# A change to a kernel

A Trainium2 kernel in raw Bass. Each change is traced through the code before it is run; then its result is given, and at the end why.

## The inputs

From the reference program:

~~~python
D_MODEL = 1024
BATCH = 1
SEQ = 256
DEPTH = 2
N_MIXERS = 2
N_RG_LAYERS = (DEPTH + 1) // 2
N_NSA_LAYERS = DEPTH // 2
RMS_EPS = 1e-6
D_FF = 4 * D_MODEL
D_RNN = D_MODEL
RG_BLOCKS = 4
RG_BLOCK_W = D_RNN // RG_BLOCKS
CONV_W = 4
RG_C = 8.0
N_HEADS = 16
HEAD_DIM = D_MODEL // N_HEADS
N_KV_GROUPS = 4
HEADS_PER_GROUP = N_HEADS // N_KV_GROUPS
CMP_LEN = 32
CMP_STRIDE = 16
CMP_RATIO = CMP_LEN // CMP_STRIDE
SLC_LEN = 64
N_SELECT = 16
WINDOW = 512
Q_BLOCK = 128
Q_COLS = N_HEADS * HEAD_DIM
KV_COLS = N_KV_GROUPS * HEAD_DIM
GATE_COLS = 3 * N_HEADS
NSA_IN_COLS = Q_COLS + 6 * KV_COLS + GATE_COLS
ALIBI_MAX = 8.0
NEG_INF = -1e30
FORCE_BONUS = 1e4
CHUNK = 64
N_A = DEPTH // 2
N_B = DEPTH - N_A
ALPHA = (2.0 * DEPTH) ** 0.25
BETA = (8.0 * DEPTH) ** -0.25
A_HEAD_DIM = 64
A_HEADS = D_MODEL // A_HEAD_DIM
LORA_W = 64
LORA_A = 64
LORA_G = 128
GN_EPS = 64e-5
B_HEAD_DIM = 64
B_HEADS = D_MODEL // (2 * B_HEAD_DIM)
SUBLN_EPS = 1e-5
REL_BUCKETS = 32
REL_MAX_DIST = 128
def setup_inputs(seed=0):
    out = dict(first_inputs(seed))
    for name, value in second_inputs(seed + 1).items():
        if name != "x":
            out[name + "_2"] = value
    return out
def setup_inputs(seed=0):
    import zlib
    import numpy as np
    out = dict(_drawn_inputs(seed))
    spreads = {}
    factors = {'norm_mix': 4.052,
     'norm_final': 2.861,
     'rg_b_a': 8.0,
     'rg_b_x': 8.0,
     'nsa_b_gate': 51.377,
     'nsa_pe_k': 60.474,
     'nsa_pe_v': 39.862,
     'a_w1_2': 5.345,
     'a_w2_2': 5.247,
     'a_a0_2': 6.697,
     'a_lnx_g_2': 16.612,
     'a_lnx_b_2': 44.118,
     'b_lam_2': 3.976,
     'b_subln_g_2': 5.523,
     'norm_ffn': 3.864}
    for name, (base, spread) in spreads.items():
        noise = np.random.default_rng([zlib.crc32(name.encode()), seed]).standard_normal(out[name].shape)
        drawn = base * np.exp(spread * noise) if base else spread * noise
        out[name] = __import__('jax').numpy.asarray(drawn.astype(out[name].dtype))
    for name, factor in factors.items():
        out[name] = (out[name] * factor).astype(out[name].dtype)
    return out
~~~

## The kernel

This version passes the check below. Parts that the changes do not touch are left out, as marked.

~~~python
import math
from contextlib import ExitStack
import concourse.bass as bass
import numpy as np
from concourse import mybir
P = 128
D = 1024
T = 256
NC = D // P
FF = 4 * D
TILE = 4096
RING = 4
# ... lines 13 to 20 left out
DH = 64
CMP_LEN, CMP_STRIDE = 32, 16
NCMP = T // CMP_STRIDE - 1
CH = 64
NT = T // CH
LEVELS = 6
KAPPA = math.exp(-0.5)
# ... lines 28 to 37 stand in the diff
TILE_AT = {name: TILE_ORDER.index(name) for name in dict.fromkeys(TILE_ORDER)}
PARAM_COLS = [("norm_mix0", 8), ("norm_mix1", 8), ("norm_ffn0", 8), ("norm_ffn1", 8), ("norm_final", 8),
              ("conv_w", 32), ("conv_b", 8), ("b_a", 8), ("b_x", 8), ("lam", 8),
              ("w_gate", 8 * 48), ("b_gate", 48), ("pe", 2 * CMP_LEN), ("w2", 2 * DH),
              ("mu", 48), ("w0", 8), ("a0", 8), ("k_k", 8), ("k_a", 8), ("r_k", 8), ("lnx_g", 8), ("lnx_b", 8),
              ("da_lam", 4), ("subln_g", 1), ("rel_bias", 8), ("ln_g", 32), ("ln_b", 32)]
PARAM_AT, NPARAM = {}, 0
for _n, _w in PARAM_COLS:
    PARAM_AT[_n] = (NPARAM, _w)
# ... lines 47 to 51 left out
for _n, _w in CONST_COLS:
    CONST_AT[_n] = (NCONST, _w)
    NCONST += _w
def slope(h):
    return 2.0 ** (-8.0 * (h + 1) / HEADS)
TURN, NTURN = {}, 0
def _turns(name, n):
# ... lines 59 to 67 stand in the diff
        _turns(("score", _u), 2)
    if 1 <= _u <= 16:
# ... lines 70 to 72 left out
for _n, _w in [("nsa_o", 4), ("rms3", 1), ("rms4", 1),
               ("w_k", 4), ("w_h", 1), ("a_h", 1), ("w_z", 4), ("a_z", 4), ("kk", 4), ("g_h", 1), ("g_z", 4),
               ("w_r", 4), ("w_v", 4), ("bonus", 4), ("vt", 4), ("gram_b", 8), ("gram_l", 4), ("bt", 4),
# ... lines 76 to 82 left out
for _n, _w in [("gn_m", 4), ("gn_v", 4), ("rw_o", 4), ("ln0", 2), ("ln1", 2),
               ("da_q", 4), ("da_k", 4), ("da_v", 4), ("bias", 6)]:
# ... lines 85 to 93 left out
for _n, _w in [("subln", 4), ("da_o", 4), ("ln2", 2), ("ln3", 2)]:
    _turns(_n, _w)
def build(nc, weights, params, consts, t5, x_in, out):
# ... lines 97 to 103 left out
    with ctx:
# ... lines 105 to 118 left out
        psum = ctx.enter_context(nc.psum_tensor("psum", [P, 8, 512], f32))
# ... lines 120 to 125 left out
        RG_Y, RG_XC, RG_R, RG_I, RG_A, RG_U, RG_HY = 3, 4, 5, 6, 7, 8, 9
        rg_xp = work[:, 10:12, :].rearrange("p a f -> p (a f)")[:, 0:NC * (T + 3)].rearrange("p (c t) -> p c t", c=NC)
        NSA_Q, NSA_O = 2, 10
        nsa_k = work[:, 3, 0:1024].rearrange("p (b c t) -> p b c t", b=2, c=2)
        nsa_v = work[:, 3, 1024:2048].rearrange("p (k b g d) -> p k b g d", k=2, b=2, g=4)
        c_in = work[:, 5, 0:1024].rearrange("p (v c t) -> p v c t", v=2, c=2)
# ... lines 132 to 134 left out
        c_pT = work[:, 7, 1024:2048].rearrange("p (h c t) -> p h c t", h=2, c=2)
        nsa_s = work[:, 8, :].rearrange("p (u q b k) -> p u q b k", u=2, q=2, b=2)
        nsa_pT = work[:, 9, 0:1536].rearrange("p (u b t) -> p u b t", u=2, b=2)
        c_v = small[:, 0:256].rearrange("p (h c d) -> p h c d", h=2, c=2)
        c_hid = small[:, 256:256 + 4 * NCMP].rearrange("p (v n) -> p v n", v=2)
        c_k = small[:, 320:320 + 2 * NCMP]
# ... lines 141 to 143 left out
        SM_LAM, SM_SP = 564, 568
        RW_K, RW_B, RW_SIG, RW_LC, RW_G, RW_R, RW_V, RW_KK, RW_P, RW_TMP = 2, 3, 4, 5, 6, 7, 8, 9, 12, 13
        RW_T1, RW_LM, RW_X, RW_VT, RW_BT, RW_KT = 2, 3, 4, 5, 7, 9
        RW_YO, RW_TMP2, RW_RSTD = 2, 3, 12
# ... lines 148 to 158 left out
        DA_Q, DA_K, DA_O, DA_SQ, DA_RSTD = 2, 3, 9, 10, 11
# ... lines 160 to 167 left out
        def sig(name):
            if name not in sems:
                sems[name] = ctx.enter_context(nc.semaphore(name))
            return sems[name]
# ... lines 172 to 179 left out
        def col(name, i=0, n=1):
            at, w = PARAM_AT[name]
            return par[:, at + i:at + i + n]
# ... lines 183 to 185 left out
        def buf(i, n=1):
            return work[:, i:i + n, :].rearrange("p a f -> p (a f)")
        def chunks(i):
            return work[:, i, :].rearrange("p (c t) -> p c t", c=NC)
        def view(ap, pattern):
            return bass.AP(ap.tensor, ap.offset, [list(ap.ap[0])] + [list(d) for d in pattern])
        def bank(q, n=512):
            return psum[:, q % 8, 0:n]
        def bank2(q, a=2):
            return psum[:, q % 8, :].rearrange("p (a t) -> p a t", a=a)
        def read_out(eng, q):
            eng.wait_ge(bank_taken[q % 8], q // 8 + 1)
# ... lines 198 to 202 left out
            def done(self, ins, name):
                self.n[name] = self.n.get(name, 0) + 1
                self.last = name
                ins.then_inc(sig(name), 1)
            def taken(self, ins, q):
                self.last = f"bank_taken{q % 8}"
                self.n[self.last] = q // 8 + 1
                ins.then_inc(bank_taken[q % 8], 1)
            def settle(self):
                self.eng.wait_ge(sig(self.last), self.n[self.last])
        block = ctx.enter_context(nc.Block())
        @block.sync
        def _(sp):
            sp.dma_start(x[:, :, :], x_in).then_inc(x_loaded, 16)
            sp.dma_start(par[:, :], params).then_inc(params_in, 16)
            sp.dma_start(con[:, :], consts).then_inc(sig("consts_in"), 16)
            sp.dma_start(t5_onehot, t5).then_inc(sig("t5_in"), 16)
            for n in range(RING):
                sp.dma_start(ring[:, n, :], weights[n, :, :]).then_inc(slot_full[n], 16)
            with sp.Fori(1, NTILES // RING) as turn:
# ... lines 223 to 229 stand in the diff
        def _(pe):
            mm = nc.tensor.matmul
            def open_bank(q):
                if q >= 8:
                    pe.wait_ge(bank_taken[q % 8], q // 8)
# ... lines 235 to 256 stand in the diff
                        last.then_inc(bank_filled, 1)
                last.then_inc(slot_used[n % RING], 1)
                add_nothing(bank(q + 1)[:, T:T + 1]).then_inc(bank_filled, 1)
# ... lines 260 to 262 left out
            def project_tokens(name, q, src):
# ... lines 264 to 279 left out
            def mlp(layer, q):
# ... lines 281 to 285 left out
                with pe.Fori(0, FBLOCKS) as i:
                    for m in range(4):
                        for k in range(NC):
                            if m == 0 and k % 2 == 0:
                                pe.wait_ge(sig("weights_split"), i * 8 + (splits0 + k // 2 + 1))
                                pe.wait_ge(sig("acts_split"), 4 * layer + k // 2 + 1)
# ... lines 292 to 294 left out
                    for m in range(4):
                        pe.wait_ge(sig("weights_split"), i * 8 + (splits0 + 4 + m + 1))
                        pe.wait_ge(sig("up_split"), i * 4 + (32 * layer + m + 1))
                        for o in range(NC):
# ... lines 299 to 304 stand in the diff
            pe.wait_ge(sig("zeroed"), 1)
# ... lines 306 to 315 stand in the diff
                for g in range(2):
                    q = TURN["rg_gates"] + 2 * blk + g
                    open_bank(q)
                    for m in range(2):
                        for k in range(2):
                            at = ((g * 4 + blk) * 2 + k) * 256 + m * P
                            last = mm(bank2(q)[:, m, :], w[:, at:at + P], chunks(RG_XC)[:, 2 * blk + k, :],
                                      start=(k == 0), stop=(k == 1))
                    if (blk, g) != (3, 1):
# ... lines 325 to 341 stand in the diff
            for kv in range(2):
                pe.wait_ge(sig("c_blocks"), kv + 1)
                for l in range(CMP_LEN):
                    for hf in range(2):
                        last = mm(psum[half(hf), q % 8, kv * 32:kv * 32 + 2 * NCMP],
                                  w[half(hf), (kv * CMP_LEN + l) * DH:(kv * CMP_LEN + l + 1) * DH],
                                  c_blocks[half(hf), kv, l, :], start=(l == 0), stop=(l == CMP_LEN - 1))
            last.then_inc(slot_used[TILE_AT["nsa_w1"] % RING], 1)
            add_nothing(bank(q)[:, 32:33]).then_inc(bank_filled, 1)
            q = TURN["gate"]
            open_bank(q)
            for th in range(2):
                for k in range(NC):
# ... lines 355 to 362 stand in the diff
            for hf in range(2):
                last = mm(psum[half(hf), q % 8, 0:2 * NCMP], col("w2", 0, DH)[half(hf), :],
                          c_hid[half(hf), 0, :], start=True, stop=True)
            last.then_inc(bank_filled, 1)
            for hf in range(2):
                q = TURN["c_v"] + hf
                open_bank(q)
                for c in range(2):
                    for i in range(4):
                        last = mm(psum[32 * i:32 * i + NCMP, q % 8, c * DH:c * DH + DH],
# ... lines 373 to 378 stand in the diff
                q = TURN["c_score"] + hf
                open_bank(q)
                for th in range(2):
                    for j in range(8):
                        at = (th * 8 + j) * 16
# ... lines 384 to 390 stand in the diff
                q = TURN["c_pT"] + hf
# ... lines 392 to 446 left out
            read_out(pe, TURN[("pv", 7)])
            project("nsa_o0", TURN["nsa_o"], chunks(NSA_O))
# ... lines 449 to 457 stand in the diff
                              start=(k == 0), stop=(k == NC - 1))
                last.then_inc(bank_filled, 1)
            def lora_down(q0, w, at, rows, hid, hid_turn, last_of_tile=False):
                read_out(pe, hid_turn)
                for m in range(NC):
# ... lines 463 to 465 left out
                    last = mm(bank2(q)[:, m % 2, :], w[rows, at + m * P:at + m * P + P], hid,
# ... lines 467 to 472 left out
            def head_sums(q0, src, ready=None, counts=None):
                for i in range(4):
                    q = q0 + i
                    if ready:
                        pe.wait_ge(sig(ready), counts[i])
                    open_bank(q)
                    mm(bank(q), cst("mean_head"), src[:, i * 512:i * 512 + 512],
                       start=True, stop=True).then_inc(bank_filled, 1)
            def per_unit(q, c0, fn, width):
                open_bank(q)
                for c in range(c0, c0 + 512 // (NT * width)):
                    for tc in range(NT):
                        for hf in range(2):
                            at = ((c - c0) * NT + tc) * width
                            lhsT, rhs = fn(half(hf), c, tc)
# ... lines 488 to 494 stand in the diff
            lora_up(TURN["a_h"], w, 512, 64, slice(64, 128), mixes[0], 3)
            lora_down(TURN["w_z"], w, 2048, slice(0, 64), lora_h[0:64, 0, :], TURN["w_h"])
            lora_down(TURN["a_z"], w, 2048, slice(64, 128), lora_h[64:128, 0, :], TURN["a_h"])
# ... lines 498 to 506 stand in the diff
                return lambda hf, c, tc: (src[hf, c, tc * CH:tc * CH + CH], cst("diag")[hf, :])
            read_out(pe, TURN["w_v"] + 3)
            for i in range(4):
                per_unit(TURN["vt"] + i, 2 * i, swap(chunks(RW_V)), CH)
# ... lines 511 to 547 left out
            for tc in range(NT):
# ... lines 549 to 562 left out
                read_out(pe, q)
                heads(q + 1, [lambda hf, c: (rw_y[hf, c, tc, :], rw_g[hf, c, :])])
                read_out(pe, q + 1)
# ... lines 566 to 570 left out
                                  lambda hf, c: (units(RW_KT)[hf, c, tc, :], units(RW_VT)[hf, c, tc, :])])
# ... lines 572 to 588 stand in the diff
            project_tokens("da_v0", TURN["da_v"], x)
# ... lines 590 to 596 left out
            read_out(pe, TURN["da_v"] + 3)
# ... lines 598 to 624 left out
            for i in range(4):
                q = TURN["subln"] + i
                pe.wait_ge(sig("da_sq"), i + 1)
# ... lines 628 to 640 stand in the diff
            done, settle = own.done, own.settle
            A = nc.scalar.activation
            def filled(q):
# ... lines 644 to 657 stand in the diff
                def split(i, j, quarter):
# ... lines 659 to 661 left out
                    f = slice(1024 * quarter, 1024 * quarter + 1024)
                    A(w_split[:, j % 2, 0, f], ring[:, n % RING, f], ACT.Copy).then_inc(sig("weights_high"), 1)
                split_acts(layer, src)
                with act.Fori(0, FBLOCKS // 2) as i:
                    for b in range(2):
                        for quarter in range(4):
                            split(i, 2 * b, quarter)
                        for m in range(4):
                            if m == 0:
                                act.wait_ge(sig("down_done"), i * 2 + ((FBLOCKS + 1) * layer + b + 1))
# ... lines 672 to 676 left out
                            A(up_split[:, 0, m, :], up_sq[:, m, :], ACT.Copy).then_inc(sig("up_high"), 1)
            q = TURN["tv"]
            filled(q)
            taken(A(tv_rows[0:8, :], psum[0:8, q % 8, 0:384], ACT.Copy), q)
            act.wait_ge(x_loaded, 16)
            square_norm()
            act.wait_ge(sig("sp_abs"), 1)
            done(A(small[:, SM_SP:SM_SP + 8], small[:, SM_SP:SM_SP + 8], ACT.Exp, scale=-1.0), "sp_exp")
            root_norm(1)
            act.wait_ge(sig("conv_padded"), 1)
            for i in range(4):
# ... lines 688 to 697 stand in the diff
                    filled(q)
                    for m in range(2):
                        c = 2 * blk + m
                        ins = A(chunks(dst)[:, c, :], bank2(q)[:, m, :], ACT.Sigmoid, bias=col(bias, c))
# ... lines 702 to 704 left out
            for i in range(2):
                for c in range(4 * i, 4 * i + 4):
                    A(chunks(RG_A)[:, c, :], chunks(RG_R)[:, c, :], ACT.Exp, scale=small[:, SM_SP + 16 + c:SM_SP + 17 + c])
                    ins = A(chunks(RG_U)[:, c, :], chunks(RG_R)[:, c, :], ACT.Tanh,
                            scale=small[:, SM_SP + 8 + c:SM_SP + 9 + c])
                done(ins, "rg_decay")
            for i in range(2):
# ... lines 712 to 749 stand in the diff
                taken(A(nsa_v[:, i, :, :, :].rearrange("p b g d -> p (b g d)"), bank(q), ACT.Copy), q)
            for i in range(2):
                q = TURN["c_pT"] + i
                filled(q)
                taken(A(c_pT[:, i, :, :].rearrange("p c t -> p (c t)"), bank(q), ACT.Copy), q)
            for u in range(17):
# ... lines 756 to 764 left out
                if u >= 1:
# ... lines 766 to 771 left out
                    for br in range(2):
# ... lines 773 to 784 stand in the diff
                filled(q)
                taken(A(chunks(RW_K)[:, 2 * i:2 * i + 2, :], bank2(q), ACT.Copy), q)
# ... lines 787 to 791 left out
            taken(A(lora_h[64:128, 0, :], psum[64:128, q % 8, 0:T], ACT.Copy), q)
# ... lines 793 to 839 left out
            for tc in range(NT):
# ... lines 841 to 846 left out
                taken(A(chunks(RW_YO)[:, :, tc * CH:tc * CH + CH],
                       bank(q + 2).rearrange("p (c i) -> p c i", c=NC), ACT.Copy), q + 2)
            for i in range(4):
                s = slice(i * 512, i * 512 + 512)
                read_out(act, TURN["gn_m"] + i)
                done(A(buf(RW_TMP2)[:, s], buf(RW_YO)[:, s], ACT.Square), "gn_sq")
            for i in range(4):
                s = slice(i * 512, i * 512 + 512)
# ... lines 855 to 862 stand in the diff
            layer_norm(2)
            for i in range(4):
                q = TURN["da_q"] + i
                filled(q)
                taken(A(chunks(DA_Q)[:, 2 * i:2 * i + 2, :], bank2(q), ACT.Copy, scale=DH ** -0.5), q)
            for i in range(4):
                q = TURN["da_k"] + i
                filled(q)
                taken(A(chunks(DA_K)[:, 2 * i:2 * i + 2, :], bank2(q), ACT.Copy), q)
# ... lines 872 to 907 left out
        def _(dve):
# ... lines 909 to 911 left out
            def filled(q):
                dve.wait_ge(bank_filled, q + 1)
            def step(ins):
                done(ins, "vector_step")
            def recip_norm(q, eps):
                filled(q)
                taken(V.tensor_scalar(stat[:, 0, 0:T], bank(q, T), eps, None, ALU.add), q)
                settle()
                done(V.reciprocal(stat[:, 0, 0:T], stat[:, 0, 0:T]), "norm_recip")
            def rms_norm(q, n, g, dst):
                recip_norm(q, RMS_EPS)
                dve.wait_ge(sig("norm_rstd"), n)
# ... lines 924 to 934 stand in the diff
                    step(V.scalar_tensor_tensor(x[:, c, :], x[:, c, :], col("ln_g", (n - 1) * 8 + c),
                                                stat[:, 0, 0:T], ALU.mult, ALU.mult))
                settle()
# ... lines 938 to 944 stand in the diff
                    filled(q)
                    xs = x[:, 2 * i:2 * i + 2, :]
                    if scale is None:
                        taken(V.tensor_tensor(xs, xs, bank2(q), ALU.add), q)
                    else:
                        taken(V.scalar_tensor_tensor(xs, xs, scale, bank2(q), ALU.mult, ALU.add), q)
            def mlp(layer, scale=None):
                n0 = TILE_AT[f"mlp{layer}"]
                src = h if scale is None else x
                def split(i, j, quarter):
                    n = n0 + j
                    dve.wait_ge(sig("weights_high"), i * 16 + (64 * layer + 4 * j + quarter + 1))
                    f = slice(1024 * quarter, 1024 * quarter + 1024)
                    V.tensor_tensor(w_split[:, j % 2, 1, f], ring[:, n % RING, f],
                                    w_split[:, j % 2, 0, f].bitcast(f32),
                                    ALU.subtract).then_inc(sig("weights_split"), 1)
                    if quarter == 3:
                        V.memset(small[:, 639:640], 0.0).then_inc(slot_used[n % RING], 1)
                for k in range(4):
                    dve.wait_ge(sig("acts_high"), 4 * layer + k + 1)
# ... lines 965 to 967 left out
                with dve.Fori(0, FBLOCKS // 2) as i:
                    for b in range(2):
                        for quarter in range(4):
                            split(i, 2 * b, quarter)
                        for m in range(4):
# ... lines 973 to 978 left out
                            V.tensor_tensor(up_split[:, 1, m, :], up_sq[:, m, :], up_split[:, 0, m, :].bitcast(f32),
                                            ALU.subtract).then_inc(sig("up_split"), 1)
                dve.wait_ge(sig("down_done"), (FBLOCKS + 1) * (layer + 1))
                for b in range(4):
                    xs, acc = x[:, 2 * b:2 * b + 2, :], psum[:, b, :].rearrange("p (a t) -> p a t", a=2)
                    if scale is None:
# ... lines 985 to 991 stand in the diff
            dve.wait_ge(x_loaded, 16)
            sp, sp8, nsp8 = (small[:, SM_SP + 8 * i:SM_SP + 8 * i + 8] for i in range(3))
            s1, s2, s3, s4 = (small[:, SM_SP + 24 + 8 * i:SM_SP + 32 + 8 * i] for i in range(4))
            step(V.tensor_scalar(s4, col("lam", 0, 8), -1.0, None, ALU.mult))
            settle()
            done(V.tensor_tensor(sp, col("lam", 0, 8), s4, ALU.max), "sp_abs")
            dve.wait_ge(sig("sp_exp"), 1)
            step(V.tensor_scalar(s1, sp, 2.0, None, ALU.add))
# ... lines 1000 to 1042 left out
            for i in range(2):
                s = slice(i * 1024, i * 1024 + 1024)
# ... lines 1045 to 1047 left out
                for c in range(4 * i, 4 * i + 4):
                    ins = V.tensor_tensor_scan(chunks(RG_HY)[:, c, :], chunks(RG_A)[:, c, :], chunks(RG_U)[:, c, :],
# ... lines 1050 to 1055 stand in the diff
            dve.wait_ge(sig("tv_stored"), 16)
            mlp(0)
            lam = view(col("da_lam"), [[2, 2]])[0:64, :]
            done(V.tensor_tensor(small[0:64, SM_LAM:SM_LAM + 2], lam, view(col("da_lam", 1), [[2, 2]])[0:64, :],
                                 ALU.mult), "lam_prod")
            read_out(dve, TURN["lam"])
            nlam = small[:, SM_NLAM:SM_NLAM + 1]
            step(V.tensor_tensor(nlam, small[:, SM_LAM + 1:SM_LAM + 2], small[:, SM_LAM:SM_LAM + 1], ALU.subtract))
# ... lines 1064 to 1067 left out
            for kv in range(2):
                read_out(dve, TURN["c_in"] + kv)
                for c in range(2):
                    src = view(c_in[:, kv, c, :], [[1, CMP_LEN], [CMP_STRIDE, NCMP]])
# ... lines 1072 to 1156 left out
            rms_norm(TURN["rms4"], 5, "norm_final", x)
            settle()
            step(V.tensor_tensor(h[:, :, 1:T], x[:, :, 0:T - 1], x[:, :, 1:T], ALU.subtract))
            step(V.tensor_scalar(h[:, :, 0:1], x[:, :, 0:1], -1.0, None, ALU.mult))
            settle()
            def mix(i, dst):
# ... lines 1163 to 1169 stand in the diff
            mix(4, 0)
            filled(TURN["w_h"])
            mix(5, 1)
            read_out(dve, TURN["w_k"] + 3)
            for c in range(NC):
                ins = V.tensor_scalar(chunks(RW_KK)[:, c, :], chunks(RW_K)[:, c, :], col("k_k", c), None, ALU.mult)
# ... lines 1176 to 1277 left out
            for i in range(4):
                q = TURN["gn_m"] + i
                filled(q)
                y = buf(RW_YO)[:, 512 * i:512 * i + 512]
                taken(V.tensor_tensor(y, y, bank(q), ALU.subtract), q)
            for i in range(4):
                q = TURN["gn_v"] + i
                filled(q)
                r = buf(RW_RSTD)[:, 512 * i:512 * i + 512]
                taken(V.tensor_scalar(r, bank(q), GN_EPS, None, ALU.add), q)
                settle()
# ... lines 1289 to 1305 stand in the diff
            layer_norm(TURN["ln1"], 2)
            for i in range(6):
# ... lines 1308 to 1365 left out
        def _(pool):
# ... lines 1367 to 1381 left out
            for l in range(1, LEVELS):
                if l > 1:
                    pool.wait_ge(bank_filled, TURN[("inv_t", l - 1)] + 4)
# ... lines 1385 to 1391 stand in the diff
def _tiles(w):
    return [w[:, i * 512:i * 512 + 512].reshape(8, P, 512).transpose(1, 0, 2).reshape(P, TILE)
            for i in range(w.shape[1] // 512)]
def _down(w):
    return [w[i * 512:i * 512 + 512].reshape(4, P, D).transpose(1, 0, 2).reshape(P, TILE)
            for i in range(w.shape[0] // 512)]
def _mlp(up, down):
    return [t for pair in zip(_tiles(up), _down(down)) for t in pair]
# ... lines 1400 to 1407 left out
def _consts():
# ... lines 1409 to 1439 left out
    return np.concatenate([np.asarray(c[name], np.float32).reshape(P, w) for name, w in CONST_COLS], 1), t5
# ... lines 1441 to 1449 stand in the diff
    kv = [w[:, D + b * 256:D + b * 256 + 256] for b in range(6)]
# ... lines 1451 to 1458 stand in the diff
    lora = [i[n][0].reshape(8, P, -1).transpose(1, 0, 2).reshape(P, -1) for n in ("a_w1_2", "a_a1_2", "a_g1_2")]
    lora += [np.concatenate([i["a_w2_2"][0], i["a_a2_2"][0]], 0), i["a_g2_2"][0]]
    t.append(np.concatenate(lora, 1))
    t += _tiles(i["a_w_r_2"][0]) + _tiles(i["a_w_v_2"][0]) + _tiles(i["a_w_o_2"][0])
    t += _mlp(i["mlp_w1_2"][0], i["mlp_w2_2"][0])
    t += _tiles(i["b_w_q_2"][0]) + _tiles(i["b_w_kv_2"]) + _tiles(i["b_w_o_2"][0])
# ... lines 1465 to 1487 left out
    return np.concatenate([np.asarray(v[name]).reshape(P, w) for name, w in PARAM_COLS], 1)
# ... lines 1489 to 1502 left out
~~~

## The check

Each version is built for the chip and then run in the instruction-level simulator with its race detector on. The run must end, and the outputs must be finite and agree with the reference within bounds. A version can fail by a data race, a semaphore race, a deadlock, NaN or inf, wrong values, a read of memory that it has not written, or a refusal by the build. The simulator fills memory that was never written with NaN and refuses most reads of bytes that still belong to an earlier tile.

## Change 1, to the kernel above

~~~diff
--- before.py
+++ after.py
@@ -28,10 +28,10 @@
 MASKED = 1e30
 FBLOCKS = FF // 512
 MLP_TILES = 2 * FBLOCKS
-NORMED_AT = (2, 4, 6, 8)
+NORMED_AT = (4, 12, 16, 24)
 TILE_ORDER = (
-    ["rg_x0", "rg_x1", "rg_y0", "rg_y1", "rg_gates", "rg_o0", "rg_o1"] + ["mlp0"] * MLP_TILES
-    + ["nsa_c", "nsa_w1", "nsa_q0", "nsa_q1", "nsa_k", "nsa_v", "nsa_o0", "nsa_o1"] + ["mlp1"] * MLP_TILES
+    ["rg_x0", "rg_x1", "rg_gates", "rg_y0", "rg_y1", "rg_o0", "rg_o1"] + ["mlp0"] * MLP_TILES
+    + ["nsa_c", "nsa_q0", "nsa_q1", "nsa_w1", "nsa_k", "nsa_v", "nsa_o0", "nsa_o1"] + ["mlp1"] * MLP_TILES
     + ["rw_k0", "rw_k1", "rw_lora", "rw_r0", "rw_r1", "rw_v0", "rw_v1", "rw_o0", "rw_o1"] + ["mlp2"] * MLP_TILES
     + ["da_q0", "da_q1", "da_k0", "da_k1", "da_v0", "da_v1", "da_o0", "da_o1"] + ["mlp3"] * MLP_TILES)
 NTILES = len(TILE_ORDER)
@@ -59,9 +59,9 @@
     global NTURN
     TURN[name] = NTURN
     NTURN += n
-for _n, _w in [("tv", 1), ("rms0", 1), ("rg_x", 4), ("rg_y", 4), ("rg_gates", 8), ("rg_o", 4), ("rms1", 1),
-               ("lam", 1), ("rms2", 1), ("c_in", 2), ("c_hid", 1),
-               ("gate", 1), ("q", 4), ("c_k", 1), ("c_v", 2), ("c_score", 2), ("k", 2), ("v", 2), ("c_pT", 2)]:
+for _n, _w in [("tv", 1), ("rms0", 1), ("rg_x", 4), ("rg_gates", 8), ("rg_y", 4), ("rg_o", 4), ("rms1", 1),
+               ("lam", 1), ("rms2", 1), ("c_in", 2), ("q", 4), ("c_hid", 1),
+               ("gate", 1), ("c_k", 1), ("c_v", 2), ("k", 2), ("c_score", 2), ("v", 2), ("c_pT", 2)]:
     _turns(_n, _w)
 for _u in range(18):
     if _u < 16:
@@ -223,7 +223,7 @@
                 for n in range(RING):
                     sp.wait_ge(slot_used[n], turn * 1)
                     sp.dma_start(ring[:, n, :], weights[turn * RING + n, :, :]).then_inc(slot_full[n], 16)
-            sp.wait_ge(sig("out_ready"), 1)
+            sp.wait_ge(sig("out_ready"), 4)
             sp.dma_start(out, h[:, :, :]).then_inc(sig("out_stored"), 16)
             sp.wait_ge(sig("out_stored"), 16)
         @block.tensor
@@ -235,22 +235,27 @@
             def tile_in(n):
                 pe.wait_ge(slot_full[n % RING], 16 * (n // RING + 1))
                 return ring[:, n % RING, :]
-            def norm_mean(q, src, ready=None, count=0):
-                if ready:
-                    pe.wait_ge(sig(ready), count)
+            def norm_mean(q, src, ready=None, n=0, turns=None, added=0):
                 open_bank(q)
                 for c in range(NC):
+                    if c % 2 == 0:
+                        if ready:
+                            pe.wait_ge(sig(ready), 4 * (n - 1) + c // 2 + 1)
+                        elif turns is not None:
+                            read_out(pe, turns + c // 2)
+                        else:
+                            pe.wait_ge(sig("mlp_added"), 4 * added + c // 2 + 1)
                     last = mm(bank(q, T), cst("mean_d"), src[:, c, :], start=(c == 0), stop=(c == NC - 1))
                 last.then_inc(bank_filled, 1)
-            def project(name, q, src, ready=None, count=0):
-                if ready:
-                    pe.wait_ge(sig(ready), count)
+            def project(name, q, src, ready=None, count=0, part=2):
                 n = TILE_AT[name]
                 w = tile_in(n)
                 for m in range(4):
                     if m % 2 == 0:
                         open_bank(q + m // 2)
                     for k in range(NC):
+                        if ready and m == 0 and k % part == 0:
+                            pe.wait_ge(sig(ready), count + k // part + 1)
                         last = mm(bank2(q + m // 2)[:, m % 2, :], w[:, k * 512 + m * P:k * 512 + m * P + P],
                                   src[:, k, :], start=(k == 0), stop=(k == NC - 1))
                     if m == 1:
@@ -299,6 +304,9 @@
                             last = product(psum[:, o // 2, (o % 2) * T:(o % 2) * T + T], w_split[:, 1, :, :],
                                            m * D + o * P, up_split, m, False, True, skip_group_check=True)
                     last.then_inc(sig("down_done"), 1)
+            def after_mlp(layer, q):
+                if q % 8 < 4:
+                    pe.wait_ge(sig("mlp_added"), 4 * layer + q % 8 + 1)
             pe.wait_ge(params_in, 16)
             pe.wait_ge(sig("consts_in"), 16)
             pe.wait_ge(sig("t5_in"), 16)
@@ -306,10 +314,8 @@
             mm(psum[0:8, TURN["tv"] % 8, 0:384], col("rel_bias", 0, 8)[0:32, :], t5_onehot,
                start=True, stop=True).then_inc(bank_filled, 1)
             norm_mean(TURN["rms0"], chunks(0), "norm_sq", 1)
-            project("rg_x0", TURN["rg_x"], h, "normed", 1)
+            project("rg_x0", TURN["rg_x"], h, "normed", 0)
             project("rg_x1", TURN["rg_x"] + 2, h)
-            project("rg_y0", TURN["rg_y"], h)
-            project("rg_y1", TURN["rg_y"] + 2, h)
             w = tile_in(TILE_AT["rg_gates"])
             for blk in range(4):
                 pe.wait_ge(sig("conv_done"), blk + 1)
@@ -325,17 +331,23 @@
                         last.then_inc(bank_filled, 1)
             last.then_inc(slot_used[TILE_AT["rg_gates"] % RING], 1)
             add_nothing(bank(q)[:, T:T + 1]).then_inc(bank_filled, 1)
-            project("rg_o0", TURN["rg_o"], chunks(RG_HY), "rg_hy", 2)
+            project("rg_y0", TURN["rg_y"], h)
+            project("rg_y1", TURN["rg_y"] + 2, h)
+            project("rg_o0", TURN["rg_o"], chunks(RG_HY), "rg_hy", 0, 4)
             project("rg_o1", TURN["rg_o"] + 2, chunks(RG_HY))
             norm_mean(TURN["rms1"], chunks(0), "norm_sq", 2)
             mlp(0, TURN["rms1"])
             q = TURN["lam"]
             open_bank(q)
+            after_mlp(0, q)
             pe.wait_ge(sig("lam_prod"), 1)
             mm(bank(q, 2), cst("mean_d", slice(0, 64)), small[0:64, SM_LAM:SM_LAM + 2],
                start=True, stop=True).then_inc(bank_filled, 1)
+            after_mlp(0, TURN["rms2"])
             norm_mean(TURN["rms2"], chunks(0), "norm_sq", 3)
-            project("nsa_c", TURN["c_in"], h, "normed", 3)
+            project("nsa_c", TURN["c_in"], h, "normed", 8)
+            project("nsa_q0", TURN["q"], h)
+            project("nsa_q1", TURN["q"] + 2, h)
             w = tile_in(TILE_AT["nsa_w1"])
             q = TURN["c_hid"]
             open_bank(q)
@@ -355,8 +367,6 @@
                     last = mm(bank(q)[:, th * 48:th * 48 + 48], h[:, k, th * P:th * P + P],
                               col("w_gate", k * 48, 48), start=(k == 0), stop=(k == NC - 1))
             last.then_inc(bank_filled, 1)
-            project("nsa_q0", TURN["q"], h)
-            project("nsa_q1", TURN["q"] + 2, h)
             read_out(pe, TURN["c_hid"])
             q = TURN["c_k"]
             open_bank(q)
@@ -373,6 +383,7 @@
                                   c_hid[half(hf), 1, c * NCMP:(c + 1) * NCMP], col("w2", DH, DH)[half(hf), :],
                                   start=True, stop=True)
                 last.then_inc(bank_filled, 1)
+            project("nsa_k", TURN["k"], h)
             read_out(pe, TURN["q"] + 3)
             read_out(pe, TURN["c_v"] + 1)
             for hf in range(2):
@@ -384,7 +395,6 @@
                         last = mm(bank(q)[:, at:at + NCMP], chunks(NSA_Q)[half(hf), j, th * P:th * P + P],
                                   c_k[half(hf), (j // 4) * NCMP:(j // 4 + 1) * NCMP], start=True, stop=True)
                 last.then_inc(bank_filled, 1)
-            project("nsa_k", TURN["k"], h)
             project_tokens("nsa_v", TURN["v"], h)
             pe.wait_ge(sig("c_probs"), 1)
             for hf in range(2):
@@ -449,9 +459,10 @@
             project("nsa_o1", TURN["nsa_o"] + 2, chunks(NSA_O))
             norm_mean(TURN["rms3"], chunks(0), "norm_sq", 4)
             mlp(1, TURN["rms3"])
+            after_mlp(1, TURN["rms4"])
             norm_mean(TURN["rms4"], chunks(0), "norm_sq", 5)
             def lora_up(q, w, at, n, out_rows, src, ready):
-                pe.wait_ge(sig("mixed"), ready)
+                pe.wait_ge(sig("mixed"), 4 * ready)
                 open_bank(q)
                 for k in range(NC):
                     last = mm(psum[out_rows, q % 8, 0:T], w[:, at + k * n:at + k * n + n], src[:, k, :],
@@ -488,7 +499,7 @@
                             last = mm(psum[half(hf), q % 8, at:at + width], lhsT, rhs, start=True, stop=True)
                 last.then_inc(bank_filled, 1)
             mixes = [chunks(0), chunks(1)]
-            project("rw_k0", TURN["w_k"], mixes[0], "mixed", 1)
+            project("rw_k0", TURN["w_k"], mixes[0], "mixed", 0)
             project("rw_k1", TURN["w_k"] + 2, mixes[0])
             w = tile_in(TILE_AT["rw_lora"])
             lora_up(TURN["w_h"], w, 0, 64, slice(0, 64), mixes[1], 2)
@@ -498,9 +509,9 @@
             head_sums(TURN["kk"], buf(RW_TMP), "kk_sq", [1, 1, 2, 2])
             lora_up(TURN["g_h"], w, 1024, 128, slice(0, 128), mixes[1], 4)
             lora_down(TURN["g_z"], w, 3072, slice(0, 128), lora_h[:, 1, :], TURN["g_h"], last_of_tile=True)
-            project("rw_r0", TURN["w_r"], mixes[0], "mixed", 5)
+            project("rw_r0", TURN["w_r"], mixes[0], "mixed", 16)
             project("rw_r1", TURN["w_r"] + 2, mixes[0])
-            project("rw_v0", TURN["w_v"], mixes[1], "mixed", 6)
+            project("rw_v0", TURN["w_v"], mixes[1], "mixed", 20)
             project("rw_v1", TURN["w_v"] + 2, mixes[1])
             head_sums(TURN["bonus"], buf(RW_TMP), "rk_prod", [1, 1, 1, 1])
             def swap(src):
@@ -572,17 +583,16 @@
             read_out(pe, TURN[("wkv", NT - 1)] + 2)
             head_sums(TURN["gn_m"], buf(RW_YO))
             head_sums(TURN["gn_v"], buf(RW_TMP2), "gn_sq", [1, 2, 3, 4])
-            project("rw_o0", TURN["rw_o"], chunks(RW_YO), "rw_out", 1)
+            project("rw_o0", TURN["rw_o"], chunks(RW_YO), "rw_out", 0)
             project("rw_o1", TURN["rw_o"] + 2, chunks(RW_YO))
-            def layer_norm(q, n):
-                norm_mean(q, x)
+            def layer_norm(q, n, **residual):
+                norm_mean(q, x, **residual)
                 norm_mean(q + 1, chunks(0), "norm_sq", 5 + n)
-            read_out(pe, TURN["rw_o"] + 3)
-            layer_norm(TURN["ln0"], 1)
+            layer_norm(TURN["ln0"], 1, turns=TURN["rw_o"])
             mlp(2, TURN["ln0"] + 1)
-            pe.wait_ge(sig("mlp_added"), 3)
-            layer_norm(TURN["ln1"], 2)
-            project("da_q0", TURN["da_q"], x, "normed", 7)
+            after_mlp(2, TURN["ln1"])
+            layer_norm(TURN["ln1"], 2, added=2)
+            project("da_q0", TURN["da_q"], x, "normed", 20)
             project("da_q1", TURN["da_q"] + 2, x)
             project("da_k0", TURN["da_k"], x)
             project("da_k1", TURN["da_k"] + 2, x)
@@ -628,13 +638,12 @@
                 open_bank(q)
                 mm(bank(q), cst("mean_d"), buf(DA_SQ)[:, i * 512:i * 512 + 512],
                    start=True, stop=True).then_inc(bank_filled, 1)
-            project("da_o0", TURN["da_o"], chunks(DA_O), "da_out", 4)
+            project("da_o0", TURN["da_o"], chunks(DA_O), "da_out", 0)
             project("da_o1", TURN["da_o"] + 2, chunks(DA_O))
-            read_out(pe, TURN["da_o"] + 3)
-            layer_norm(TURN["ln2"], 3)
+            layer_norm(TURN["ln2"], 3, turns=TURN["da_o"])
             mlp(3, TURN["ln2"] + 1)
-            pe.wait_ge(sig("mlp_added"), 4)
-            layer_norm(TURN["ln3"], 4)
+            after_mlp(3, TURN["ln3"])
+            layer_norm(TURN["ln3"], 4, added=3)
         @block.scalar
         def _(act):
             own = Count(act)
@@ -644,14 +653,24 @@
                 act.wait_ge(bank_filled, q + 1)
             def taken(ins, q):
                 own.taken(ins, q)
-            def square_norm():
-                done(A(chunks(0), x[:, :, :], ACT.Square), "norm_sq")
+            def square_norm(turns=None, added=None, centred=None):
+                for i in range(4):
+                    if turns is not None:
+                        read_out(act, turns + i)
+                    if added is not None:
+                        act.wait_ge(sig("mlp_added"), 4 * added + i + 1)
+                    if centred is not None:
+                        if i < 3:
+                            act.wait_ge(sig("centred"), 3 * (centred - 1) + i + 1)
+                        else:
+                            read_out(act, TURN[f"ln{centred - 1}"])
+                    done(A(chunks(0)[:, 2 * i:2 * i + 2, :], x[:, 2 * i:2 * i + 2, :], ACT.Square), "norm_sq")
             def root_norm(n):
                 act.wait_ge(sig("norm_recip"), n)
                 done(A(stat[:, 0, 0:T], stat[:, 0, 0:T], ACT.Sqrt), "norm_rstd")
             def split_acts(layer, src):
-                act.wait_ge(sig("normed"), NORMED_AT[layer])
                 for k in range(4):
+                    act.wait_ge(sig("normed"), NORMED_AT[layer] + k + 1)
                     done(A(act_split[:, 0, 2 * k:2 * k + 2, :], src[:, 2 * k:2 * k + 2, :], ACT.Copy), "acts_high")
             def mlp(layer, src):
                 n0 = TILE_AT[f"mlp{layer}"]
@@ -688,10 +707,6 @@
                 q = TURN["rg_x"] + i
                 filled(q)
                 taken(A(rg_xp[:, 2 * i:2 * i + 2, 3:3 + T], bank2(q), ACT.Copy), q)
-            for i in range(4):
-                q = TURN["rg_y"] + i
-                filled(q)
-                taken(A(chunks(RG_Y)[:, 2 * i:2 * i + 2, :], bank2(q), ACT.Gelu_apprx_tanh), q)
             for blk in range(4):
                 for g, (dst, bias) in enumerate(((RG_R, "b_a"), (RG_I, "b_x"))):
                     q = TURN["rg_gates"] + 2 * blk + g
@@ -712,38 +727,40 @@
                 act.wait_ge(sig("rg_sq"), i + 1)
                 u = buf(RG_U)[:, i * 1024:i * 1024 + 1024]
                 done(A(u, u, ACT.Sqrt), "rg_root")
-            read_out(act, TURN["rg_o"] + 3)
-            square_norm()
+            for i in range(4):
+                q = TURN["rg_y"] + i
+                filled(q)
+                taken(A(chunks(RG_Y)[:, 2 * i:2 * i + 2, :], bank2(q), ACT.Gelu_apprx_tanh), q)
+            square_norm(turns=TURN["rg_o"])
             root_norm(2)
             act.wait_ge(sig("tv_stored"), 16)
             mlp(0, h)
             q = TURN["lam"]
             filled(q)
             taken(A(small[:, SM_LAM:SM_LAM + 2], bank(q, 2), ACT.Exp, scale=float(D)), q)
-            act.wait_ge(sig("mlp_added"), 1)
-            square_norm()
+            square_norm(added=0)
             root_norm(3)
             for kv in range(2):
                 q = TURN["c_in"] + kv
                 filled(q)
                 ins = A(c_in[:, kv, :, :], bank2(q), ACT.Copy)
                 taken(ins, q)
+            for i in range(4):
+                q = TURN["q"] + i
+                filled(q)
+                taken(A(chunks(NSA_Q)[:, 2 * i:2 * i + 2, :], bank2(q), ACT.Copy, scale=DH ** -0.5), q)
             q = TURN["c_hid"]
             filled(q)
             A(c_hid[:, 0, :], bank(q)[:, 0:2 * NCMP], ACT.Gelu_apprx_tanh)
             taken(A(c_hid[:, 1, :], bank(q)[:, 32:32 + 2 * NCMP], ACT.Gelu_apprx_tanh), q)
             read_out(act, TURN["gate"])
             done(A(small[:, 352:448], small[:, 352:448], ACT.Sigmoid), "gates_done")
-            for i in range(4):
-                q = TURN["q"] + i
-                filled(q)
-                taken(A(chunks(NSA_Q)[:, 2 * i:2 * i + 2, :], bank2(q), ACT.Copy, scale=DH ** -0.5), q)
+            for i in range(2):
+                q = TURN["k"] + i
+                filled(q)
+                taken(A(nsa_k[:, i, :, :], bank2(q), ACT.Copy), q)
             act.wait_ge(sig("c_logits"), 1)
             done(A(c_s, c_s, ACT.Exp), "c_exp")
-            for i in range(2):
-                q = TURN["k"] + i
-                filled(q)
-                taken(A(nsa_k[:, i, :, :], bank2(q), ACT.Copy), q)
             for i in range(2):
                 q = TURN["v"] + i
                 filled(q)
@@ -773,12 +790,10 @@
                         q = TURN[("pT", v)] + br
                         filled(q)
                         taken(A(nsa_pT[:, v % 2, br, :], bank(q, 384), ACT.Copy), q)
-            read_out(act, TURN["nsa_o"] + 3)
-            square_norm()
+            square_norm(turns=TURN["nsa_o"])
             root_norm(4)
             mlp(1, h)
-            act.wait_ge(sig("mlp_added"), 2)
-            square_norm()
+            square_norm(added=1)
             root_norm(5)
             for i in range(4):
                 q = TURN["w_k"] + i
@@ -855,8 +870,7 @@
                 act.wait_ge(sig("gn_recip"), i + 1)
                 done(A(buf(RW_RSTD)[:, s], buf(RW_RSTD)[:, s], ACT.Sqrt), "gn_rstd")
             def layer_norm(n):
-                read_out(act, TURN[f"ln{n - 1}"])
-                square_norm()
+                square_norm(centred=n)
                 root_norm(5 + n)
             layer_norm(1)
             mlp(2, x)
@@ -924,11 +938,16 @@
                 for c in range(NC):
                     ins = V.scalar_tensor_tensor(dst[:, c, :], x[:, c, :], col(g, c), stat[:, 0, 0:T],
                                                  ALU.mult, ALU.mult)
-                done(ins, "normed")
+                    if c % 2:
+                        done(ins, "normed")
             def layer_norm(q, n, last=False):
                 filled(q)
-                taken(V.tensor_tensor(x[:, :, :], x[:, :, :], view(bank(q, T), [[0, NC], [1, T]]),
-                                      ALU.subtract), q)
+                for i in range(4):
+                    xs = x[:, 2 * i:2 * i + 2, :]
+                    ins = V.tensor_tensor(xs, xs, view(bank(q, T), [[0, 2], [1, T]]), ALU.subtract)
+                    if i < 3:
+                        done(ins, "centred")
+                taken(ins, q)
                 recip_norm(q + 1, LN_EPS)
                 dve.wait_ge(sig("norm_rstd"), 5 + n)
                 for c in range(NC):
@@ -938,7 +957,8 @@
                 for c in range(NC):
                     ins = V.tensor_scalar((h if last else x)[:, c, :], x[:, c, :], col("ln_b", (n - 1) * 8 + c),
                                           None, ALU.add)
-                done(ins, "out_ready" if last else "normed")
+                    if c % 2:
+                        done(ins, "out_ready" if last else "normed")
             def residual(name, scale=None):
                 for i in range(4):
                     q = TURN[name] + i
@@ -985,7 +1005,7 @@
                         ins = V.tensor_tensor(xs, xs, acc, ALU.add)
                     else:
                         ins = V.scalar_tensor_tensor(xs, xs, scale, acc, ALU.mult, ALU.add)
-                done(ins, "mlp_added")
+                    done(ins, "mlp_added")
             done(V.memset(zeros[:, :], 0.0), "zeroed")
             done(V.memset(rg_xp[:, :, 0:3], 0.0), "conv_padded")
             dve.wait_ge(params_in, 16)
@@ -1050,6 +1070,9 @@
                                                0.0, ALU.mult, ALU.add)
                 step(ins)
                 settle()
+            for i in range(2):
+                s = slice(i * 1024, i * 1024 + 1024)
+                read_out(dve, TURN["rg_y"] + 2 * i + 1)
                 done(V.tensor_tensor(buf(RG_HY)[:, s], buf(RG_HY)[:, s], buf(RG_Y)[:, s], ALU.mult), "rg_hy")
             residual("rg_o")
             rms_norm(TURN["rms1"], 2, "norm_ffn0", h)
@@ -1163,7 +1186,8 @@
                 for c in range(NC):
                     ins = V.scalar_tensor_tensor(chunks(dst)[:, c, :], h[:, c, :], col("mu", 8 * i + c), x[:, c, :],
                                                  ALU.mult, ALU.add)
-                done(ins, "mixed")
+                    if c % 2:
+                        done(ins, "mixed")
             mix(2, 0)
             mix(1, 1)
             filled(TURN["w_k"] + 3)
@@ -1289,17 +1313,18 @@
                 done(V.reciprocal(r, r), "gn_recip")
             for i in range(4):
                 s = slice(512 * i, 512 * i + 512)
+                y = buf(RW_YO)[:, s]
                 dve.wait_ge(sig("gn_rstd"), i + 1)
-                step(V.tensor_tensor(buf(RW_YO)[:, s], buf(RW_YO)[:, s], buf(RW_RSTD)[:, s], ALU.mult))
-            settle()
-            for c in range(NC):
-                y = chunks(RW_YO)[:, c, :]
-                ins = V.tensor_scalar(y, y, col("lnx_g", c), col("lnx_b", c), ALU.mult, ALU.add)
-            step(ins)
-            settle()
-            step(V.tensor_tensor(buf(RW_YO), buf(RW_YO), buf(RW_V), ALU.add))
-            settle()
-            done(V.tensor_tensor(buf(RW_YO), buf(RW_YO), buf(RW_G), ALU.mult), "rw_out")
+                step(V.tensor_tensor(y, y, buf(RW_RSTD)[:, s], ALU.mult))
+                settle()
+                for c in (2 * i, 2 * i + 1):
+                    yc = chunks(RW_YO)[:, c, :]
+                    ins = V.tensor_scalar(yc, yc, col("lnx_g", c), col("lnx_b", c), ALU.mult, ALU.add)
+                step(ins)
+                settle()
+                step(V.tensor_tensor(y, y, buf(RW_V)[:, s], ALU.add))
+                settle()
+                done(V.tensor_tensor(y, y, buf(RW_G)[:, s], ALU.mult), "rw_out")
             residual("rw_o", ALPHA)
             layer_norm(TURN["ln0"], 1)
             mlp(2, ALPHA)
@@ -1385,7 +1410,7 @@
                 m = cst("inv_mask")[:, l * CH:l * CH + CH]
                 nc.gpsimd.tensor_tensor(lm, gb_u[:, :, 0, :], view(m, [[0, 32], [1, CH]]),
                                         ALU.mult).then_inc(sig("inv_masked"), 1)
-            pool.wait_ge(sig("mlp_added"), 3)
+            pool.wait_ge(sig("mlp_added"), 12)
             for at, off, n in ((0, P, P), (P, 0, T)):
                 src = bass.AP(tv_dram.tensor, off, [[1, P], [384, 8], [1, n]])
                 pool.dma_start(da_flipped[:, :, at:at + n], src).then_inc(sig("bias_in"), 16)
@@ -1441,9 +1466,10 @@
 def _weights(i):
     t = []
     w = i["rg_w_in"][0]
-    t += _tiles(w[:, D:]) + _tiles(w[:, :D])
+    t += _tiles(w[:, D:])
     gates = np.stack([i["rg_w_a"][0], i["rg_w_x"][0]]).reshape(2, 4, 2, P, 256)
     t.append(gates.transpose(3, 0, 1, 2, 4).reshape(P, TILE))
+    t += _tiles(w[:, :D])
     t += _tiles(i["rg_w_out"][0]) + _mlp(i["mlp_w_up"][0], i["mlp_w_down"][0])
     w = i["nsa_w_in"][0]
     order = np.concatenate([np.arange(h * DH, h * DH + DH) for h in _head_order()])
@@ -1451,8 +1477,9 @@
     t += _tiles(np.concatenate([kv[0], kv[1]], 1))
     w1 = np.stack([i["nsa_w1_k"][0], i["nsa_w1_v"][0]]).reshape(2, CMP_LEN, DH, DH)
     w1 = w1.transpose(2, 0, 1, 3).reshape(DH, TILE)
+    t += _tiles(w[:, :D][:, order])
     t.append(np.concatenate([w1, w1], 0))
-    t += _tiles(w[:, :D][:, order]) + _tiles(np.concatenate([kv[2], kv[4]], 1))
+    t += _tiles(np.concatenate([kv[2], kv[4]], 1))
     t += _tiles(np.concatenate([kv[3], kv[5]], 1))
     t += _tiles(i["nsa_w_out"][0][order]) + _mlp(i["mlp_w_up"][1], i["mlp_w_down"][1])
     t += _tiles(i["a_w_k_2"][0])
~~~

### Trace

1. Hunks in order.
- NORMED_AT becomes (4, 12, 16, 24). TILE_ORDER moves rg_gates before rg_y, and nsa_q0/q1 before nsa_w1.
- TURN moves the gates, q and k turns, hence their banks.
- `out_ready` is awaited at 4.
- `norm_mean` and `project` wait in parts on norm_sq, bank_taken, mlp_added and normed.
- `after_mlp` is new and guards banks 0..3.
- The PE program is reordered to match. nsa_c uses base 8, `lora_up` uses 4*ready, and rw_k, rw_r and rw_v use 0, 16 and 20.
- rw_out, da_out and rg_hy are awaited in parts. da_q0 uses base 20.
- ACT: `square_norm` runs in four parts, `split_acts` waits per part, and the rg_y, q and k evacuations move.
- DVE: normed, centred, mixed, mlp_added, out_ready and rw_out are signalled per part, and the rg_hy product gets its own loop.
- Pool waits mlp_added 12. `_weights` is reordered.

2. Tiles. `_weights` now emits x-half, gates, y-half, rg_o, and later nsa_c, q, w1, k, v. TILE_ORDER reads the same: rg_x0, rg_x1, rg_gates, rg_y0, rg_y1, and nsa_c, nsa_q0, nsa_q1, nsa_w1, nsa_k. PE consumes them in that order, so the ring agrees.

3. RG turns: tv 0, rms0 1, rg_x 2..5, gates 6..13, rg_y 14..17, rg_o 18..21, rms1 22, lam 23, rms2 24. Gate q=10 waits for bank 2 at 1, from rg_x q=2. rg_y q=14 waits for bank 6 at 1, from gate 6. rg_o q=18 waits for bank 2 at 2, from gate 10. ACT takes rg_y after both rg_root. Can this cycle with DVE? DVE waits for rg_y only in the second loop, after the scans, and the roots depend only on rg_sq. No cycle forms.

4. rg_hy. For i=0 DVE awaits `read_out(dve, TURN["rg_y"] + 1)` and reads chunks 0..3 of RG_Y. ACT wrote them in two instructions on a strict FIFO queue, the later one carrying the awaited increment. The scan output is settled. PE with part=4 awaits 1 at k=0 and 2 at k=4, matching halves of 1024 columns.

5. norm_sq. Call n gives counts 4(n-1)+1..4n. PE for n=1 waits 1..4; for ln0, n=6, it waits 21..24. ACT calls are five rms, then ln, so these agree. `centred` gives three per layer norm. ACT waits 3(n-1)+1..3 and then `read_out(ln{n-1})` for the last part, which matches `taken(ins, q)`.

6. mlp_added gives four per layer. `after_mlp(0, 23)` is bank 7 and adds no wait; the lam matmul still waits for lam_prod, issued after DVE's mlp(0). `after_mlp(0, 24)` is bank 0 and waits 1, DVE's read of accumulator b=0. c_in on banks 1 and 2 follows norm_sq 12, which follows mlp_added 4. `layer_norm(ln1, added=2)` waits 9..12. Pool's 12 is the end of layer 2, as 3 was. Layer by layer these hold.

7. NSA: q 27..30, c_hid 31, gate 32, c_k 33, c_v 34..35, k 36..37, c_score 38..39, v 40..41. c_score q=38 uses bank 6, last used by q=30, which ACT takes before c_hid. k q=36 uses bank 4, last used by q=28. ACT takes k before waiting for c_logits, and PE issues k before c_score, so the orders agree. The address of c_s is in omitted lines.

8. mixed gives four per call: mix calls 1 to 6 end at 4, 8, ..., 24. rw_k base 0 waits 1..4. lora_up 2 waits 8, 3 waits 12, 4 waits 16. rw_r base 16 waits 17..20; rw_v base 20 waits 21..24. These are right. rw_out i covers chunks 2i and 2i+1, with a settle between dependent ops. The increments of da_out are omitted, so its partition is not judged.

9. normed. Who signals it? `rms_norm` does on every call, and `layer_norm` does unless `last`. Before the change the waits were 1 (rms0), NORMED_AT 2 (rms1), 3 (rms2), 4 (rms3), 6 (mlp2) and 7 (da_q0), 8 (mlp3). The fifth is `rms_norm(TURN["rms4"], 5, "norm_final", x)`, which is printed. So ln0 is the sixth, ln1 the seventh, ln2 the eighth.
With four per call: rms0 1..4, rms1 5..8, rms2 9..12, rms3 13..16, rms4 17..20, ln0 21..24, ln1 25..28, ln2 29..32.

10. Waits against that. `act.wait_ge(sig("normed"), NORMED_AT[layer] + k + 1)`: layer 0 base 4 gives 5..8, which is rms1. Layer 1 base 12 gives 13..16, which is rms3. Layer 2 base 16 gives 17..20, which is rms4, not ln0. Layer 3 base 24 gives 25..28, which is ln1, not ln2. da_q0 base 20 gives 21..24, which is ln0, not ln1. The last three are one norm early and are already met.

11. Does another line order ACT's read of x in mlp2? ACT runs `layer_norm(1)`: the squares, then `root_norm(6)`, which increments norm_rstd. `mlp(2, x)` follows, and its first action is `split_acts`, copying `src[:, 2 * k:2 * k + 2, :]` with src = x. Its wait of 17 has stood since rms4, before the mixes. DVE waits `sig("norm_rstd"), 5 + n` = 6 and only then multiplies x by ln_g and stat, settles, and adds ln_b. ACT's Copy of chunks 0,1 and DVE's writes of the same chunks are thus both released by the same Sqrt, with no wait between them. The engines are independent processors synchronised only through semaphores, as the Trainium skill's architecture overview says, so nothing orders this read and write. The race exists on every schedule.

12. da_q0 likewise: after norm_sq 28 for ln1 PE waits 21..24, already met, and streams x while DVE still has to subtract-scale and add in ln1. mlp3's split repeats step 11. The early waits cannot hang. The values read are written memory, so no NaN source appears, though they would be wrong as well.

13. The final store: out_ready gives four in the last layer_norm, and sync waits 4. Closed.

14. Weighing: the RG and NSA reordering and the other counters trace clean on the printed lines. The certain fault met first is in mlp2, where ACT copies x for act_split unordered with DVE's ln0 writes of x. Wrong values would follow from the same cause, but the race detector would meet the unordered accesses first. The forecast is a data race.

Verdict before the run: it fails with a data race (chance of passing: 3 in 100).

### Result

The version failed with a data race.

~~~text
RaceCondition: Single-core race (core 0)
WRITE(x) without proper synchronization with prior op READ(x) which is Activation instruction #548, but this WRITE is only synchronized with Activation instructions through #547.
Prior Instruction I-5806 : ACT Activation wait:S[normed]>=17 out=[dt.float32r@act_split_49_set:[[4096, 128], [1, 512]]] in=[dt.float32@x_set:[[2048, 128], [1, 512]], 0, 1, 0] func=ActivationFunctionType.Copy  update:S[acts_high]++1
Current Instruction I-7326 : DVE TensorScalarPtr wait:S[norm_rstd]>=6 out=[dt.float32@x_set:[[2048, 128], [1, 256]]] in=[dt.float32@x_set:[[2048, 128], [1, 256]], dt.float32@par_set+845:[[909, 128], [1, 1]], dt.float32@stat_set:[[256, 128], [1, 256]]] op0=AluOpType.mult reverse0=False op1=AluOpType.mult reverse1=False apply_transpose=False is_tensor_scalar_addr=False is_scalar_tensor_tensor=True is_tensor_tensor_scan=False negate_second_output=False  update:S[vector_step]++1
~~~

## Trying a fix

Steps 9 to 11 found it. ACT's Copy waiting `normed` >= 17 is mlp2's `split_acts`; DVE's write waiting `norm_rstd` >= 6 is ln0's scaling of `x`. `NORMED_AT` needs 20 and 28 for layers 2 and 3. Step 10's `da_q0` needs base 24.

~~~diff
--- before.py
+++ after.py
@@ -29,5 +29,5 @@
 FBLOCKS = FF // 512
 MLP_TILES = 2 * FBLOCKS
-NORMED_AT = (4, 12, 16, 24)
+NORMED_AT = (4, 12, 20, 28)
 TILE_ORDER = (
     ["rg_x0", "rg_x1", "rg_gates", "rg_y0", "rg_y1", "rg_o0", "rg_o1"] + ["mlp0"] * MLP_TILES
@@ -593,5 +593,5 @@
             after_mlp(2, TURN["ln1"])
             layer_norm(TURN["ln1"], 2, added=2)
-            project("da_q0", TURN["da_q"], x, "normed", 20)
+            project("da_q0", TURN["da_q"], x, "normed", 24)
             project("da_q1", TURN["da_q"] + 2, x)
             project("da_k0", TURN["da_k"], x)
~~~

With four increments per norm, ln0 ends at 24, ln1 at 28 and ln2 at 32. The patched waits 21..24, 25..28 and 29..32 each follow DVE's `ln_b` write of the chunk pair then read. All counts are reached before DVE waits for those readers, so no deadlock appears. The remaining risk is a second fault that the first hid in the later layers, such as the left-out `da_out` increments. Chance of passing: 89 in 100.

The patched version passed the check.

The run confirms that the three bases together clear the check; the patched version was not run on a chip. The patch cures the fault and gives up no part of the change: the per-part waits stay, moved to the norm whose values are read. No run tested 28 or `da_q0`'s 24 alone; they rest on the count of norms. The forecast's doubt about `da_out` concerned left-out lines, and the pass shows no fault there.

## Why change 1 failed

The deciding rule is that engines are ordered only through semaphores, as the Trainium skill's architecture overview states. A wait that an earlier norm has already met adds no order between ACT's copy and DVE's scaling. Before the change, layer 2's base of 6 was ln0's own single signal, and it protected this read. A chip would be harmed: the split can take x before scale and bias. That was not run.

The trace in hindsight. The forecast was right: step 11 named the very pair that the message reports. Step 12 is wrong in one place: "DVE still has to subtract-scale and add in ln1". The PE wait for norm_sq 28 follows the centring subtraction, so only the scale and the bias add remain. Its two further faults, in `da_q0` and mlp3, were not run alone; the patched version corrects both. The deciding steps 9 to 11 hold. Step 7 left the address of c_s open and step 8 the increments of da_out, because those lines are omitted; the pass raises no objection to either.

To carry over. When a signal is split into several increments per call, list every call that raises it, including calls nobody waits on, and recompute each waiting base as increments per call times the calls before the one whose writes are read. A base one call too low orders the reader after the previous call only, not after those writes.
